# A change to a kernel

A Trainium2 kernel in raw Bass. Each change is traced through the code before it is run; then its result is given, and at the end why.

## The inputs

From the reference program:

~~~python
D_MODEL = 1024
BATCH = 1
SEQ = 512
DEPTH = 2
N_MEM = 256
EPS = 1e-6
SC_WIDTH = D_MODEL // 2
SC_GROUPS = 8
CONV_K = 3
POOL_WIDTH = D_MODEL // 2
POOL_WINDOWS = (2, 4, 8, 16)
POOL_GROUP = POOL_WIDTH // len(POOL_WINDOWS)
EVEN_IN = 3 * SC_WIDTH + POOL_WIDTH
EVEN_MIX = SC_WIDTH + POOL_WIDTH
ML_HEADS = 4
ML_HEAD_DIM = 128
ML_WIDTH = ML_HEADS * ML_HEAD_DIM
ML_CHUNK = 64
MLA_HEADS = 8
QK_NOPE = 64
QK_ROPE = 32
V_DIM = 64
Q_LORA = 384
KV_LORA = 256
MLA_WIDTH = MLA_HEADS * V_DIM
Q_BLOCK = 128
ROPE_THETA = 10000.0
ODD_SIZES = (ML_WIDTH, ML_WIDTH, ML_WIDTH, ML_WIDTH, 2 * ML_HEADS, Q_LORA, KV_LORA, QK_ROPE)
ODD_SPLIT = tuple(int(v) for v in np.cumsum(ODD_SIZES)[:-1])
ODD_IN = sum(ODD_SIZES)
ODD_MIX = ML_WIDTH + MLA_WIDTH
XA_HEADS = 4
XA_HEAD_DIM = 128
XA_WIDTH = XA_HEADS * XA_HEAD_DIM
FFN_HIDDEN = ((8 * D_MODEL + 3 * 256 - 1) // (3 * 256)) * 256
N_EVEN = (DEPTH + 1) // 2
N_ODD = DEPTH // 2
D_MIX = D_MODEL
N_DIRS = 2
DN_HEADS = 4
DN_DK = 128
def setup_inputs(seed=0):
    out = dict(first_inputs(seed))
    for name, value in second_inputs(seed + 1).items():
        if name != "x":
            out[name + "_2"] = value
    return out
def setup_inputs(seed=0):
    import zlib
    import numpy as np
    out = dict(_drawn_inputs(seed))
    spreads = {}
    factors = {'norm_xattn_g': 4.639,
     'mem_norm_g': 3.179,
     'od_q_norm_g': 8.0,
     'od_kv_norm_g': 6.548,
     'ffn1_norm_2': 3.444,
     'dn_norm_2': 19.439,
     'hy_f_freq_2': 8.0,
     'hy_norm_2': 13.217,
     'ffn2_norm_2': 5.882,
     'final_norm_2': 8.42}
    for name, (base, spread) in spreads.items():
        noise = np.random.default_rng([zlib.crc32(name.encode()), seed]).standard_normal(out[name].shape)
        drawn = base * np.exp(spread * noise) if base else spread * noise
        out[name] = __import__('jax').numpy.asarray(drawn.astype(out[name].dtype))
    for name, factor in factors.items():
        out[name] = (out[name] * factor).astype(out[name].dtype)
    return out
~~~

## The kernel

This version passes the check below. Parts that the changes do not touch are left out, as marked.

~~~python
from contextlib import ExitStack
import numpy as np
import concourse.bass as bass
from concourse import mybir
ALU = mybir.AluOpType
ACT = mybir.ActivationFunctionType
AX = mybir.AxisListType
F32 = mybir.dt.float32
F32R = mybir.dt.float32r
P = 128
S = 512
TC = S // P
# ... lines 13 to 19 left out
EVEN_ORDER = [3, 2, 1, 0]
# ... lines 21 to 39 left out
        self.nb, self.kc, self.upb, self.bpu = nb, kc, upb, bpu
        self.layer, self.step = layer, step
        self.first = first
        self.hold = hold
        self.half = half
# ... lines 45 to 51 left out
def linear(name, nblocks, kc, upb=1, bpu=1, out="fm", **kw):
# ... lines 53 to 102 left out
    for st in stages:
        st.reader = reader
        if st.kind == "norm" and st.src == "X":
            reader = st
        st.plain = plain
        st.late = st.kind == "norm" and st.src == "X"
        st.fused = st.gain == "ffn1n0"
        st.own, st.early, st.turned = st.n, 0, 0
        plain += st.kind == "latent"
        if st.kind in ("norm", "rms"):
# ... lines 113 to 125 left out
        st.opens = st.kind == "linear" and prev is not None and prev.late
# ... lines 127 to 130 left out
        elif st.kind not in ("silu_qk", "rope", "net", "prep"):
# ... lines 132 to 134 left out
        st.next_unit = u
        st.u0, st.b0, st.h0, st.nrm, st.ffn = u, b, h, norms, ffns
        st.sq0, st.su0, st.sa0 = squared, summed, added
        st.paired = st.kind in ("norm", "rms") and st.src in ("X", "HY")
        st.alone = st.late and st.own == st.n
        st.nth = seen.get(st.kind, 0)
# ... lines 141 to 163 left out
    for n, st in enumerate([st for st in stages if st.frees]):
        st.nth_free, st.frees.freed_by = n, st
    hyenas = [st for st in stages if st.kind == "norm" and st.src == "HY"]
    for n, st in enumerate(hyenas):
        st.nrm_hy = n
        joined = stages[stages.index(st) + 1]
        joined.joins = st
        st.joined_by = joined
    for st in stages:
        st.n_blocks = b
        st.last = st.kind == "linear" and st.u0 + st.nu == u
# ... lines 175 to 179 left out
def units_plain(w, kc=None):
    kc = w.shape[0] // P
# ... lines 182 to 192 left out
def pack_weights(t, stages):
    even = [c * P for c in EVEN_ORDER]
    units = []
    for st in stages:
# ... lines 197 to 350 left out
def const_columns():
# ... lines 352 to 364 left out
    half = 16
    freq = (np.float32(10000.0) ** (-np.arange(half, dtype=np.float32) / np.float32(half))).astype(np.float32)
    parts = {"ident": ident, "invcnt": invcnt.reshape(P, -1), "mask": mask, "tri": tri, "rot": rot, "freq": freq[idx % half][:, None]}
# ... lines 368 to 372 left out
def build(nc, wall, xT, memT, params, consts, pos, poolw, params2, consts2, feats, decays, mats, filters, out):
# ... lines 374 to 379 left out
    with ctx:
        top = [(nc.sbuf_base + 255) // 256 * 256]
        def place(name, shape, dt=F32, at=None):
            size = 4 * int(np.prod(shape[1:]))
            size = (size + 31) // 32 * 32
            where = top[0] if at is None else at
            if at is None:
# ... lines 387 to 397 left out
        def sem(name):
            return ctx.enter_context(nc.semaphore(name))
# ... lines 400 to 414 left out
        T = place("T", [P, 2, S])
# ... lines 416 to 488 left out
        ACC = ctx.enter_context(nc.psum_tensor("ACC", [P, 4, S], F32))
        MIX = ctx.enter_context(nc.psum_tensor("MIX", [P, 4, S], F32))
# ... lines 491 to 626 left out
        kf_sp = sem("kf_sp")
        kf_ev = sem("kf_ev")
        kf_out = [sem(f"kf_out{i}") for i in range(2)]
        kf_back = [sem(f"kf_back{i}") for i in range(2)]
        kf_k = sem("kf_k")
        hy_so = sem("hy_so")
# ... lines 633 to 638 stand in the diff
        hy_y = sem("hy_y")
        hy_z = sem("hy_z")
        ml_scale = sem("ml_scale")
        def periods(eng, st, body):
            n = -(-st.nb // (2 * st.bpu))
            lo = 1 if st.opens else 0
# ... lines 645 to 668 left out
        follows_cross = lambda st: st.norm is not None and st.norm.feeder in crossed
# ... lines 670 to 675 left out
        for st in stages:
# ... lines 677 to 685 left out
        unrolled = lambda st: st.out == "even" or st.name in ("od_rest", "kv_nope", "kv_v")
        def blocks_back(eng, p, d):
            for b in range(4):
                rows = slice(32 * b, 32 * b + 32)
                src = blocks_out.rearrange("(d b p m) r x -> d b p r m x", d=2, b=4, p=2)[d, b, p]
                eng.dma_start((XI, XIT)[d][rows, d, 8 * p:8 * p + 8, rows], src).then_inc(solved_landed[p], 16)
        def cell_columns(k, heads):
            return (LN[:, k, :] if k else LN0[:]).rearrange("p (c h) -> p c h", c=TC)[:, :, heads[0]:heads[-1] + 1]
        def head_sums(h):
            return MIX[:, 2, :] if h < 3 else ACC[:, 3 if after_cells % 2 == 0 else 0, :]
# ... lines 696 to 701 stand in the diff
        def causal_turned(kc):
            return [MIX[:, 0, :], MIX[:, 1, 0:384], MIX[:, 0, 0:256], MIX[:, 1, 384:512]][kc]
        def done_after(st, i, j):
            n, add = unit_of(st, i, (j // st.bpu + 1) * st.upb)
            return n + add
# ... lines 707 to 742 left out
        BX = put("BX", [P, 32, 32])
# ... lines 744 to 751 left out
        ZS = put("ZS", [P, 2, 4, S])
# ... lines 753 to 758 left out
        ZT = place("ZT", [P, 4, S], at=raw_at + 4 * 16 * S)
# ... lines 760 to 766 left out
        FWK = place("FWK", [P, 2, 2, 2, 256], at=raw_at + 4 * (8 + 8 + 4) * S)
# ... lines 768 to 779 left out
        def _(sp):
# ... lines 781 to 786 left out
            def load(st, i, j):
# ... lines 788 to 793 left out
                cols = unit_tiles[n] * P
                sp.dma_start(RAW[n % 2][:, 0:cols], wall[bass.ds(n + add, 1), :, 0:cols])\
                    .then_inc(w_landed[n % 2], 16)
            for st in stages:
                if st.kind == "delta":
                    L = st.layer
                    for h in range(4):
                        sp.wait_ge(dn_at, 4 * L + h + 1)
                        for b in range(4):
                            rows = slice(32 * b, 32 * b + 32)
# ... lines 804 to 825 left out
        def _(pool):
# ... lines 827 to 831 left out
            for st in stages:
# ... lines 833 to 839 left out
                if st.kind == "delta":
                    l = st.layer
                    pool.wait_ge(block_done, st.b0)
                    pool.dma_start(FWK[:].rearrange("p a b c d -> p (a b c d)"), mats[:, 0:2048]).then_inc(kf_fwd, 16)
# ... lines 844 to 866 left out
                    pool.dma_start(FWK[:].rearrange("p a b c d -> p (a b c d)"), mats[:, 0:2048]).then_inc(hy_m, 16)
# ... lines 868 to 892 left out
        def _(pe):
            def three(out_ap, wh, wl, hh, hl, first, last):
                pe.matmul(out_ap, wh, hh, start=first, stop=False)
                pe.matmul(out_ap, wh, hl, start=False, stop=False)
                return pe.matmul(out_ap, wl, hh, start=False, stop=last)
            def keep_clock(bank, n):
                for _ in range(n):
                    pe.matmul(bank[:, 0:P], ONES[:], ONES[:], start=True, stop=True)
            def pe_linear(st):
# ... lines 902 to 904 left out
                def period(i):
# ... lines 906 to 913 left out
                    for j in in_period(st, i):
# ... lines 915 to 922 left out
                        for q in range(st.upb):
# ... lines 924 to 931 left out
                            if first_unit is False and isinstance(i, int) and n + add == 1:
# ... lines 933 to 973 left out
                            else:
                                for m in range(1 if st.half and isinstance(i, int) and i * bpp + j == st.nb - 1 else 2):
                                    if second_block and m == 1 and not st.norm.fused and not follows_cross(st):
                                        sum_paired(st.norm) if st.norm.alone else late_scale(st.norm)
                                    for k in ks:
# ... lines 979 to 982 left out
                                        if m == 0 and src_h is HH and not st.whole:
                                            pe.wait_ge(h_ready, st.hin + k + 1)
                                        if m == 0 and src_h is HIDH:
# ... lines 986 to 1007 left out
                        if st.out == "even" and (i, j) == (2, 0):
                            memory_sums()
                        if st.out == "even" and (i, j) == (3, 0):
# ... lines 1011 to 1016 left out
            def joined_opening(st, norm):
                def products(j, ms, ks):
                    bank, slot = 2 * ((st.b0 + j) % 2), (st.u0 + j) % 2
                    for k in ks:
                        for m in ms:
                            c0 = (2 * k + m) * P
                            last = three(ACC[:, bank + m, :], WH[slot][:, c0:c0 + P], WL[slot][:, c0:c0 + P], HH[:, k, :], HL[:, k, :],
# ... lines 1024 to 1040 left out
            def cells_opening(st):
                cell = st.hall - 4
                def products(j, ms, ks):
                    bank, slot = 2 * ((st.b0 + j) % 2), (st.u0 + j) % 2
                    for k in ks:
                        for m in ms:
                            c0 = (2 * k + m) * P
                            last = three(ACC[:, bank + m, :], WH[slot][:, c0:c0 + P], WL[slot][:, c0:c0 + P], HH[:, k, :], HL[:, k, :],
# ... lines 1049 to 1213 left out
            def pe_delta(st):
# ... lines 1215 to 1228 left out
                def products(h):
                    if h:
                        pe.wait_ge(dn_at, 4 * L + h)
                    for c in range(TC):
                        cs = slice(c * P, c * P + P)
                        mm = pe.matmul(ACC[:, 2 + c // 2, 256 * (c % 2):256 * (c % 2) + 256], DQ[:, 4 + h, cs],
                                       DQ[:, h:h + 5:4, cs], start=True, stop=True)
# ... lines 1236 to 1245 left out
                def joined(d, lev):
                    w = (32, 64)[lev]
                    return [(slice(o + w * d, o + w * d + w), slice(o + w - w * d, o + 2 * w - w * d)) for o in ((0, 64), (0,))[lev]]
                def columns(c, rows):
                    return slice(c * P + rows.start, c * P + rows.stop)
# ... lines 1251 to 1322 left out
                def output(p, s):
# ... lines 1324 to 1326 left out
                    if s:
                        for d in range(2):
                            for a in range(2):
                                h, b, cs = 2 * p + a, 2 * d + a, slice(at[d] * P, at[d] * P + P)
                                qe = E1[:, h, cs] if d == 0 else DQ[:, h, cs]
                                pe.matmul(MIX[:, 2 + a, cs], ST[:, (s - 1) % 2, b, :], qe, start=False, stop=False, skip_group_check=True)
                    pe.wait_ge(dn_ub, 8 * L + 4 * p + s + 1)
                    for d in range(2):
                        for a in range(2):
                            h, b, cs = 2 * p + a, 2 * d + a, slice(at[d] * P, at[d] * P + P)
                            mm = pe.matmul(MIX[:, 2 + a, cs], UB[:, b, :], AT[:, h, d, at[d], :], start=(s == 0 and d == 0),
# ... lines 1338 to 1340 left out
                def filters_made(o, q):
                    p, kc = q // 2, q % 2
                    bank = (ACC[:, 0:2], MIX[:, 2:4], MIX[:, 0:2], ACC[:, 2:4])[q]
# ... lines 1344 to 1352 left out
                    first = 1 + p + 2 * P * kc
                    for k in range(2):
                        mm = pe.matmul(bank[:, k, :], HD[:, first:first + 2 * P - 1:2], WF[:, o, k, :], start=True, stop=True)
                    mm.then_inc(kf_f, 1)
                def filter_spectrum(o, fc):
                    bank = (ACC, MIX)[fc]
# ... lines 1359 to 1362 left out
                    for cs in range(2):
                        for p in range(2):
                            for kc in range(2):
                                q = 2 * p + kc
                                src = FS0[:, cs, q, :] if o == 0 else FS1[:, q, :] if cs == 0 else (FS1A, FS1B)[q // 2][:, q % 2, :]
                                mm = pe.matmul(bank[:, 2 * cs + p, :], FWK[:, cs, p, kc, fc * P:fc * P + P], src,
# ... lines 1369 to 1451 left out
                def signal_turned(half):
                    for q in (2 * half, 2 * half + 1):
                        p, kc = q // 2, q % 2
                        for m in range(4):
                            first = p + 2 * P * kc
                            mm = pe.transpose(ACC[:, q, m * P:m * P + P], HY[:, m, first:first + 2 * P - 1:2], ident)
                    mm.then_inc(hy_zt, 1)
                def signal_spectrum(fc, p, css):
                    bank = (ACC, MIX)[fc]
                    for cs in css:
                        for kc in range(2):
                            mm = pe.matmul(bank[:, 2 * cs + p, :], FWK[:, cs, p, kc, fc * P:fc * P + P], ZT[:, 2 * p + kc, :],
# ... lines 1464 to 1481 left out
                pe.wait_ge(hy_ztc, 4 * L + 2)
                pe.wait_ge(hy_m, 16 * (L + 1))
                signal_spectrum(0, 1, (0, 1)).then_inc(hy_so, 1)
                pe.wait_ge(dn_oc, 4 * L + 4)
                head_scales(1, MIX[:, 0:2])
                signal_spectrum(0, 0, (0, 1)).then_inc(hy_sp, 1)
                signal_spectrum(1, 1, (1,))
                pe.wait_ge(t_ready, st.h0 + 4)
                signal_spectrum(1, 1, (0,)).then_inc(hy_so, 1)
                signal_spectrum(1, 0, (0, 1)).then_inc(hy_sp, 1)
# ... lines 1492 to 1501 left out
            def pe_hyena(st):
                L = st.layer
                def next_spectrum(n):
                    for m in range(4):
                        pe.wait_ge(hy_z, 8 * L + m + 1)
                        for q in (2, 3, 0, 1):
                            first = q // 2 + 2 * P * (q % 2)
# ... lines 1509 to 1527 stand in the diff
                            for p in range(2):
                                for cs in range(2):
                                    mm = pe.matmul(ACC[:, m, 256 * p:256 * p + 256], ZS[:, fc, 2 * p + cs, m * P:m * P + P],
                                                   INV[:, cs, p, fc, :], start=(fc == cs == p == 0), stop=(fc == 1 and cs == 1),
                                                   skip_group_check=True)
# ... lines 1533 to 1538 left out
            def pe_mla(st):
# ... lines 1540 to 1571 left out
                def output(h):
# ... lines 1573 to 1575 left out
                    rows = slice(64 * (h % 2), 64 * (h % 2) + 64)
# ... lines 1577 to 1645 left out
            for st in stages:
                {"linear": pe_linear, "norm": pe_norm, "rms": pe_norm, "mem": lambda st: None, "latent": lambda st: None,
                 "even": pe_even, "xattn": pe_xattn, "rope": lambda st: None, "mla": pe_mla, "mlstm": pe_mlstm,
                 "net": pe_net, "prep": pe_prep, "silu_qk": lambda st: None, "delta": pe_delta, "hyena": pe_hyena}[st.kind](st)
        @block.scalar
        def _(act):
            step = Steps(act, act_step)
            def split_hi(n, add, i, st=None):
# ... lines 1654 to 1658 left out
                cols = unit_columns(n, add, st)
                act.activation(WH[n % 2][:, 0:cols], RAW[n % 2][:, 0:cols], ACT.Copy).then_inc(w_hi, 1)
            def act_linear(st):
                def period(i):
                    for j in in_period(st, i):
                        b = i * (2 * st.bpu) + (st.b0 + j)
                        pair = (st.b0 + j) % 2
                        for q in range(st.upb):
                            if st.bpu == 1 or j % st.bpu == 0:
# ... lines 1668 to 1671 left out
                                if st.half and isinstance(i, int) and i == j == 0:
# ... lines 1673 to 1709 left out
                        if st.out == "nope":
                            act.wait_ge(unit_done, done_after(st, i, j))
                            dst = DEST[st.dest][0:64, 4 * j:4 * j + 4, :].rearrange("p (m e) n -> p m e n", e=2)
                            act.activation(dst[:, :, 1, :], ACC[64:128, 2 * pair:2 * pair + 2, :], ACT.Copy).then_inc(nope_copied, 1)
# ... lines 1714 to 1716 left out
                        if st.out in ("conv5", "conv3"):
                            act.wait_ge(block_done, b + 1)
                            for m in range(2):
                                ch = i * 4 + (2 * (st.first + j) + m)
                                dst = DEST[st.dest][:, bass.ds(ch, 1), :].rearrange("p a n -> p (a n)")
                                if st.out == "conv5":
                                    a = act.activation(dst, CVT[:, j, m, :], ACT.Copy,
# ... lines 1724 to 1729 left out
                        if st.out == "even" and j == 0:
# ... lines 1731 to 1733 left out
                            act.activation(EV_GC[:], ACC[:, 2 * pair, :], ACT.Copy).then_inc(ev_gc, 1)
# ... lines 1735 to 1739 left out
            def hi_chunks(h0, dests, width=S, first=0):
                for c, d in list(enumerate(dests))[first:]:
                    act.wait_ge(t_ready, h0 + c + 1)
                    act.activation(HH[:, d, 0:width], T[:, (h0 + c) % 2, 0:width], ACT.Copy).then_inc(h_hi, 1)
            def late_hi(st, first, end):
# ... lines 1745 to 1751 left out
                for c in range(first, end):
# ... lines 1753 to 1756 left out
                    if st.b0 == 0 and c == 2:
                        act.wait_ge(w_landed[0], 16)
                        act.activation(WH[0][:, 8 * P:], RAW[0][:, 8 * P:], ACT.Copy).then_inc(w_hi, 1)
                    act.activation(HH[:, slot_of(st, c), :], X[:, c, :], ACT.Copy, scale=gain_of(st, c)).then_inc(h_hi, 1)
# ... lines 1761 to 1772 left out
            def act_squares(st, first=None, end=None):
# ... lines 1774 to 1779 left out
                if st.paired:
                    for k in range((st.n - st.own) // 2 if first is None else first, st.n // 2 if end is None else end):
# ... lines 1782 to 1813 left out
            def act_even(st):
                act.wait_ge(unit_done, st.u0)
                for c in range(4):
                    act.wait_ge(block_done, st.b0 - 6 + 2 * c)
                    act.activation(HH[:, c, :], EV_YA[:, c, :], ACT.Copy).then_inc(h_hi, 1)
                hi_chunks(st.h0, range(8), first=4)
# ... lines 1820 to 1841 left out
            def copy_turned(st, h):
# ... lines 1843 to 1846 left out
                act.activation(XPT[:, h % 2, :, :], MIX[:, 0:2, :], ACT.Copy).then_inc(xs_copied, 1)
            def act_mem(st):
                act.wait_ge(mem_dve, 3)
                for c in range(KD):
                    act.wait_ge(slot_free, 7 * st.freed_by.nth_free + c // 2 + 1)
                    act.activation(mem_part(HH, c), MEM[:, c, :], ACT.Copy, scale=par(st.gain, c)).then_inc(h_hi, 1)
# ... lines 1853 to 1866 left out
            def act_latent(st):
                act.wait_ge(unit_done, st.next_unit)
                act.wait_ge(norm_done, st.plain + 1)
                for c in range(5):
                    act.activation(HH[:, c, :], OZ[:, c, :], ACT.Copy).then_inc(h_hi, 1)
            def memory_squares():
                act.wait_ge(side_landed, MEM_IN)
                for half in range(2):
                    a = act.activation(MSQ[:, 4 * half:4 * half + 4, :], MEM[:, 4 * half:4 * half + 4, :], ACT.Square)
# ... lines 1876 to 1914 left out
            def act_delta(st):
# ... lines 1916 to 1927 left out
                def copy_tokens(h):
# ... lines 1929 to 1931 left out
                    act.activation(DQ[:, 4 + h:9 + h:4, :], MIX[:, 0:2, :], ACT.Copy).then_inc(dn_kv, 1)
                def grown_keys(p, a):
# ... lines 1934 to 1938 left out
                    for d in range(2):
                        for c in range(TC):
                            k = act.activation(KG[:, a, d, c, :], DQ[:, 4 + h, c * P:c * P + P], ACT.Copy, scale=EG[:, d, c, h:h + 1])
                    k.then_inc(dn_kgd, 1)
                def copy_left(p, a, lev):
                    act.wait_ge(dn_y, 8 * L + 4 * p + 2 * lev + a + 1)
                    act.activation(YS[:, a].rearrange("p d c n -> p d (c n)"), ACC[:, 2 * a:2 * a + 2, :], ACT.Copy).then_inc(dn_yc, 1)
                def copy_keys(p, a):
                    act.wait_ge(dn_uw, 4 * L + 2 * p + a + 1)
                    act.activation(WT[:, 2 * p + a].rearrange("p d c n -> p d (c n)"), ACC[:, 2 * a:2 * a + 2, :], ACT.Copy,
                                   scale=-1.0).then_inc(dn_wt, 1)
                def copy_values(p, s):
# ... lines 1951 to 1955 left out
                    act.activation(SQ[:, 0, :], MIX[:, 0, :], ACT.Copy).then_inc(dn_ub, 1)
                def copy_out(p):
                    act.wait_ge(dn_o, 2 * L + p + 1)
                    for a in range(2):
                        act.activation(DQ[:, 8 + 2 * p + a, :], MIX[:, 2 + a, :], ACT.Copy).then_inc(dn_oc, 1)
                def keep_spectrum(o, fc):
                    act.wait_ge(kf_sp, 4 * L + 2 * o + fc + 1)
                    for i in range(2):
                        if o or fc:
                            act.wait_ge(kf_out[i], 64 * L + 16 * (2 * o + fc))
                        act.activation((SQ, T)[i][:], (ACC, MIX)[fc][:, 2 * i:2 * i + 2, :], ACT.Copy).then_inc(kf_ev, 1)
# ... lines 1967 to 2002 left out
                def head_hi(h):
                    act.wait_ge(t_ready, st.h0 + h + 1)
                    act.activation(HH[:, h, :], DQ[:, 8 + h, :], ACT.Copy).then_inc(h_hi, 1)
                def copy_signal(half):
                    act.wait_ge(hy_zt, 4 * L + 2 - half)
                    act.activation(ZT[:, 2 * half:2 * half + 2, :], ACC[:, 2 * half:2 * half + 2, :], ACT.Copy).then_inc(hy_ztc, 1)
# ... lines 2009 to 2034 left out
            def act_hyena(st):
                L = st.layer
                for o in range(2):
                    n = 2 * L + o
                    if o:
                        for half in (1, 0):
# ... lines 2041 to 2052 stand in the diff
                if st.step == 0:
                    return
                act.wait_ge(angle_ready, 2)
                act.activation(SIN[:], ANG[:, 2, :], ACT.Sin)
                act.activation(COS[:], ANG[:, 3, :], ACT.Sin).then_inc(rope_act, 1)
            def key_roped():
                act.wait_ge(rope_done, 1)
                act.activation(KM[64:96, :, :], SQ[0:32, 0, :].unsqueeze(1).to_broadcast([32, 8, S]), ACT.Copy).then_inc(rope_act, 1)
            def query_roped(m):
                act.wait_ge(rope_done, m + 2)
                for j in range(4):
                    a = act.activation(QM[64:96, 4 * m + j, :], QR[32 * j:32 * j + 32, m, :], ACT.Copy)
                a.then_inc(rope_act, 1)
            def act_mla(st):
                act.wait_ge(ml_columns, 1)
                act.activation(LA[:].rearrange("p a b -> p (a b)"), MIX[:, 3, 0:16], ACT.Copy)
# ... lines 2069 to 2090 left out
            def copy_causal(h, part):
# ... lines 2092 to 2095 left out
                act.activation(MPT[:, at:at + (512, 512, 256)[part]], MIX[:, (0, 1, 0)[part], 0:(512, 512, 256)[part]], ACT.Copy)\
                    .then_inc(ma_copied, 1)
            def act_mlstm(st):
# ... lines 2099 to 2120 left out
                hi_chunks(st.h0, range(4), first=2)
# ... lines 2122 to 2127 left out
            act.activation(PRE[:], ONES[:, 0:1], ACT.Copy)
            act.wait_ge(half_landed, 16)
            act.activation(WH[0][:, 0:8 * P], RAW[0][:, 0:8 * P], ACT.Copy).then_inc(half_hi, 1)
            for st in stages:
                {"linear": act_linear, "norm": act_norm, "rms": act_rms, "mem": act_mem, "latent": act_latent,
                 "even": act_even, "xattn": act_xattn, "rope": act_rope, "mla": act_mla, "mlstm": act_mlstm,
                 "net": act_net, "prep": act_prep, "silu_qk": act_silu_qk, "delta": act_delta, "hyena": act_hyena}[st.kind](st)
        @block.vector
        def _(v):
            step = Steps(v, dve_step)
            fin = Steps(v, fin_step)
            def split_lo(n, add, i, st=None):
                v.wait_ge(w_hi, n + add + 1)
                cols = unit_columns(n, add, st)
                v.tensor_tensor(WL[n % 2][:, 0:cols], RAW[n % 2][:, 0:cols], WH[n % 2][:, 0:cols], ALU.subtract).then_inc(w_lo, 1)
            def dve_linear(st):
                per = {"ffn": 2, "even": 7, "conv5": 14, "conv3": 6}.get(st.out, 0)
# ... lines 2145 to 2157 left out
                def period(i):
                    if not (st.opens and isinstance(i, int) and i == 0) and not unrolled(st):
                        step.n = i * per + n0
                    for j in in_period(st, i):
                        b = i * (2 * st.bpu) + (st.b0 + j)
                        pair = (st.b0 + j) % 2
                        for q in range(st.upb):
                            if st.bpu == 1 or j % st.bpu == 0:
# ... lines 2166 to 2168 left out
                                if st.half and isinstance(i, int) and i == j == 0:
# ... lines 2170 to 2200 left out
                        off = i * (2 * st.bpu) + (j + (st.first if st.out == "fm" else 0))
                        if st.out in ("conv5", "conv3"):
                            taps = (0, 1, 3, 4) if st.out == "conv5" else (0, 2)
                            mid = 2 if st.out == "conv5" else 1
                            cv = i * 2 + (12 * st.layer + (6 if st.out == "conv3" else 0) + st.first + j + 1)
# ... lines 2206 to 2210 left out
                            for k in taps:
                                for m in range(2):
                                    ch = i * 4 + (2 * (st.first + j) + m)
                                    sh = k - mid
                                    to = slice(max(0, -sh), S - max(0, sh))
                                    fr = slice(max(0, sh), S - max(0, -sh))
# ... lines 2217 to 2224 left out
                        elif st.out == "fm" and st.half and isinstance(off, int) and off == st.nb - 1:
# ... lines 2226 to 2265 left out
                        elif st.out == "ffn":
# ... lines 2267 to 2276 left out
                            v.tensor_tensor(HIDL[:, bass.ds(off, 1), :], T[:, j:j + 1, :], HIDH[:, bass.ds(off, 1), :],
                                            ALU.subtract).then_inc(hid_ready, 1)
# ... lines 2279 to 2281 left out
                        elif st.out == "even" and j == 0:
# ... lines 2283 to 2296 left out
                        elif st.out == "even":
# ... lines 2298 to 2312 left out
            def chunks(h0, n, produce, dests, width=S):
                for c in range(n + 1):
# ... lines 2315 to 2318 left out
                    if c:
                        v.wait_ge(h_hi, h0 + c)
                        v.tensor_tensor(HL[:, dests[c - 1], 0:width], T[:, (h0 + c - 1) % 2, 0:width],
                                        HH[:, dests[c - 1], 0:width], ALU.subtract).then_inc(h_ready, 1)
# ... lines 2323 to 2359 left out
            def late_chunks(st, first, end):
                for c in range(first, end):
                    if st.b0 == 0 and c == 2:
                        v.wait_ge(w_hi, 1)
                        v.tensor_tensor(WL[0][:, 8 * P:], RAW[0][:, 8 * P:], WH[0][:, 8 * P:], ALU.subtract).then_inc(w_lo, 1)
# ... lines 2365 to 2367 left out
                    v.scalar_tensor_tensor(HL[:, slot_of(st, c), :], X[:, c, :], gain_of(st, c), HH[:, slot_of(st, c), :], ALU.mult, ALU.subtract)\
                        .then_inc(h_ready, 1)
            def scaled_squares(first, end):
                for c in range(first, end):
# ... lines 2372 to 2415 left out
            def pooled_values(at):
# ... lines 2417 to 2427 left out
                v.tensor_tensor(EV_PD[:, at, 0:16], EV_PD[:, at, 0:16], EV_XB[:, at, 0:16], ALU.subtract).then_inc(pooled, 1)
# ... lines 2429 to 2463 left out
            def dve_latent(st):
                for c in range(5):
                    v.wait_ge(h_hi, st.h0 + c + 1)
                    v.tensor_tensor(HL[:, c, :], OZ[:, c, :], HH[:, c, :], ALU.subtract).then_inc(h_ready, 1)
# ... lines 2468 to 2473 left out
            def dve_even(st):
                v.wait_ge(block_done, st.b0)
                def lo(c):
                    v.wait_ge(h_hi, st.h0 + c + 1)
                    src = EV_YA[:, c, :] if c < 4 else T[:, (st.h0 + c) % 2, :]
                    v.tensor_tensor(HL[:, c, :], src, HH[:, c, :], ALU.subtract).then_inc(h_ready, 1)
# ... lines 2480 to 2496 left out
            def dve_xattn(st):
# ... lines 2498 to 2515 left out
                def lo(c):
                    v.wait_ge(h_hi, st.h0 + c + 1)
                    v.tensor_tensor(HL[:, c, :], T[:, (st.h0 + c) % 2, :], HH[:, c, :], ALU.subtract).then_inc(h_ready, 1)
# ... lines 2519 to 2533 left out
            def dve_rope(st):
# ... lines 2535 to 2538 left out
                for dst, quarter in [((2, 0.0), (3, 0.25))[st.step]]:
                    step(v.tensor_scalar(ANG[:, 1, :], ANG[:, 0, :], TURN, quarter, ALU.mult, ALU.add))
                    step(v.tensor_scalar(ANG[:, 1, :], ANG[:, 1, :], ROUND, None, ALU.add))
                    step(v.tensor_scalar(ANG[:, 1, :], ANG[:, 1, :], ROUND, None, ALU.subtract))
# ... lines 2543 to 2560 left out
            def dve_mla(st):
# ... lines 2562 to 2579 left out
                def pair_lo(c):
                    v.wait_ge(h_hi, st.h0 + c + 1)
                    v.tensor_tensor(HL[:, 4 + c, :], T[:, (st.h0 + c) % 2, :], HH[:, 4 + c, :], ALU.subtract).then_inc(h_ready, 1)
# ... lines 2583 to 2594 left out
            def dve_mlstm(st):
                v4 = lambda ap: ap.rearrange("p (a b) -> p a b", a=TC)
                v.wait_ge(ml_acts, 3)
                def statistics(part, heads):
                    v.wait_ge(ml_ssq, heads[-1] + 1)
                    cols = lambda k: cell_columns(k, heads)
# ... lines 2601 to 2603 left out
                    step(v.tensor_copy(cols(1), den))
                    step(v.scalar_tensor_tensor(cols(1), cols(1), -1.0, cols(1), ALU.mult, ALU.max))
                    step(v.tensor_tensor(cols(1), cols(1), cols(0), ALU.max))
                    step(v.reciprocal(cols(4), cols(1)))
                    step(v.tensor_tensor(cols(5), cols(4), cols(4), ALU.mult))
                    step(v.tensor_tensor(cols(5), cols(5), ssq, ALU.mult))
                    v.tensor_scalar(cols(2), cols(5), 1.0 / P, EPS, ALU.mult, ALU.add).then_inc(ml_var, 1)
                    v.wait_ge(ml_root, part + 1)
                    newton(cols(6), cols(2), cols(3), cols(7), cols(5))
                    step(v.tensor_tensor(cols(6), cols(6), cols(4), ALU.mult))
# ... lines 2614 to 2647 left out
            def out_head(st, h):
# ... lines 2649 to 2653 left out
                v.tensor_tensor(HL[:, h, :], T[:, (st.h0 + h) % 2, :], HH[:, h, :], ALU.subtract).then_inc(h_ready, 1)
            def dve_prep(st):
# ... lines 2656 to 2682 left out
                if st.step == 5:
# ... lines 2684 to 2692 left out
                    step(v.tensor_tensor(GT[:, 1], GT[:, 2], GT[:, 0], ALU.subtract))
                    for d in range(2):
                        a = v.tensor_tensor(GT[:, 8, d], GT[:, 0, d], dch(GL[:, 6])[:, d], ALU.subtract)
                    a.then_inc(dn_gc, 1)
            def dve_delta(st):
# ... lines 2698 to 2704 left out
                def differences(h):
                    sums = ACC[:, 0:2, :] if h % 2 == 0 else MIX[:, 2:4, :]
                    v.wait_ge(dn_gb, 4 * L + h + 1)
                    step(v.tensor_tensor(DT[:, h], both(sums), over(GB, h), ALU.subtract))
# ... lines 2709 to 2714 left out
                def decayed_filters(o, q):
                    bank = (ACC[:, 0:2], MIX[:, 2:4], MIX[:, 0:2], ACC[:, 2:4])[q]
                    v.wait_ge(kf_f, 8 * L + 4 * o + q + 1)
                    if o == 0:
                        v.tensor_tensor(FS0[:, :, q, :], bank, DEC[:, q:q + 1, :].to_broadcast([P, 2, S]), ALU.mult).then_inc(kf_fd, 1)
                    else:
                        v.tensor_tensor(FS1[:, q, :], bank[:, 0, :], DEC[:, q, :], ALU.mult)
                        v.tensor_tensor((FS1A, FS1B)[q // 2][:, q % 2, :], bank[:, 1, :], DEC[:, q, :], ALU.mult).then_inc(kf_fd, 1)
                def solve_blocks():
# ... lines 2724 to 2726 left out
                    for j in range(31):
# ... lines 2728 to 2731 left out
                        done = v.tensor_tensor(BX[:, j + 1:32, 0:n], BX[:, j + 1:32, 0:n], tmp, ALU.subtract)
                        if j < 30:
                            step(done)
                    done.then_inc(blocks_solved, 1)
                def turn_blocks(p):
                    v.wait_ge(solved_landed[p], 128 * (L + 1))
                    v.wait_ge(kf_sp, 4 * L + 4)
                    for h in (2 * p, 2 * p + 1):
                        m = slice(TC * h, TC * h + TC)
                        v.transpose(XIT[:, 0, m].rearrange("p c n -> p (c n)"), XI[:, 0, m].rearrange("p c n -> p (c n)"))
                        v.transpose(XI[:, 1, m].rearrange("p c n -> p (c n)"), XIT[:, 1, m].rearrange("p c n -> p (c n)")).then_inc(dn_xt, 1)
                def corner(tile, a, h, d, rows, cols):
                    return v.tensor_scalar(tile[rows, d, TC * h:TC * h + TC, cols],
                                           ACC[rows, 2 * a + d, :].rearrange("p (c n) -> p c n", c=TC)[:, :, cols], -1.0, None, ALU.mult)
                def keep_right(p, a):
                    v.wait_ge(dn_t, 12 * L + 6 * p + a + 1)
                    h = 2 * p + a
                    for o in (0, 64):
                        corner(XI, a, h, 0, slice(o + 32, o + 64), slice(o, o + 32))
                        k = corner(XI, a, h, 1, slice(o, o + 32), slice(o + 32, o + 64))
                    k.then_inc(dn_tc, 1)
                def keep_turned(p, a):
                    v.wait_ge(dn_t, 12 * L + 6 * p + 2 + a + 1)
                    h = 2 * p + a
                    for o in (0, 64):
                        corner(XIT, a, h, 0, slice(o, o + 32), slice(o + 32, o + 64))
                        k = corner(XIT, a, h, 1, slice(o + 32, o + 64), slice(o, o + 32))
                    k.then_inc(dn_tc, 1)
                def keep_last(p, a):
                    v.wait_ge(dn_t, 12 * L + 6 * p + 4 + a + 1)
                    h = 2 * p + a
                    corner(XIT, a, h, 0, slice(0, 64), slice(64, 128))
                    corner(XIT, a, h, 1, slice(64, 128), slice(0, 64)).then_inc(dn_tc, 1)
# ... lines 2765 to 2819 left out
                def norm_sums(p, sums):
                    w = slice(8 * p, 8 * p + 8)
# ... lines 2822 to 2824 left out
                def norm_scale(p):
                    w = slice(8 * p, 8 * p + 8)
# ... lines 2827 to 2838 left out
                def low(h):
                    v.wait_ge(h_hi, st.h0 + h + 1)
                    v.tensor_tensor(HL[:, h, :], DQ[:, 8 + h, :], HH[:, h, :], ALU.subtract).then_inc(h_ready, 1)
# ... lines 2842 to 2868 left out
            def filter_differences(o, fc):
                return v.tensor_tensor(KS[:, fc, 1:4:2, :], KR[o][:, fc, 0:4:2, :], KR[o][:, fc, 1:4:2, :], ALU.subtract)
            def dve_net(st):
# ... lines 2872 to 2877 left out
                step(v.tensor_scalar(a, MIX[0:64, 1, :], PAR2[0:64, p0 + i:p0 + i + 1], PAR2[0:64, p0 + 3:p0 + 4], ALU.add, ALU.mult))
                step(v.tensor_scalar(b, a, TURN, ROUND, ALU.mult, ALU.add))
                step(v.tensor_scalar(b, b, ROUND, None, ALU.subtract))
                step(v.scalar_tensor_tensor(a, b, -PI2[0], a, ALU.mult, ALU.add))
                step(v.scalar_tensor_tensor(a, b, -PI2[1], a, ALU.mult, ALU.add))
                step(v.scalar_tensor_tensor(a, b, -PI2[2], a, ALU.mult, ALU.add))
# ... lines 2884 to 2900 stand in the diff
                        step(v.tensor_tensor(y[:, 0:2], pt[:, 0:2], pt[:, 2:4], ALU.subtract))
                        step(v.tensor_tensor(swapped(PT2[:]), swapped(ZS[:, fc]), swapped(KS[:, fc])[:, ::-1], ALU.mult))
                        step(v.tensor_tensor(y[:, 2:4], pt[:, 0:2], pt[:, 2:4], ALU.add))
                        v.tensor_tensor(z[:, 0:2], y[:, 0:4:2], y[:, 1:4:2], ALU.add)
                        v.tensor_tensor(z[:, 2:4], y[:, 0:4:2], y[:, 1:4:2], ALU.subtract).then_inc(hy_a, 1)
                for o in range(2):
                    n = 2 * L + o
                    if o:
                        v.wait_ge(kf_back[1], 16 * (L + 1))
                        for fc in range(2):
                            filter_sums(1, fc)
                            last = filter_differences(1, fc)
# ... lines 2913 to 2920 stand in the diff
                        v.wait_ge(hy_y, 4 * n + at + 1)
                        y = ACC[:, m, :].rearrange("p (two t) -> p t two", two=2)
                        z = HY[:, m, :].rearrange("p (t two) -> p t two", two=2)
                        step(v.scalar_tensor_tensor(z, z, par(f"skip{L}", 4 * o + m), y, ALU.mult, ALU.add))
                        v.tensor_tensor(HY[:, m, :], HY[:, m, :], HY[:, 4 + 4 * o + m, :], ALU.mult).then_inc(hy_z, 1)
                split_lo(st.next_unit + 1, 0, 0)
# ... lines 2927 to 2937 left out
            v.tensor_tensor(WL[0][:, 0:8 * P], RAW[0][:, 0:8 * P], WH[0][:, 0:8 * P], ALU.subtract).then_inc(half_lo, 1)
            for st in stages:
                {"linear": dve_linear, "norm": dve_norm, "rms": dve_rms, "mem": lambda st: None, "latent": dve_latent,
                 "even": dve_even, "xattn": dve_xattn, "rope": dve_rope, "mla": dve_mla, "mlstm": dve_mlstm,
# ... lines 2942 to 2969 left out
~~~

## The check

Each version is built for the chip and then run in the instruction-level simulator with its race detector on. The run must end, and the outputs must be finite and agree with the reference within bounds. A version can fail by a data race, a semaphore race, a deadlock, NaN or inf, wrong values, a read of memory that it has not written, or a refusal by the build. The simulator fills memory that was never written with NaN and refuses most reads of bytes that still belong to an earlier tile.

## Change 1, to the kernel above

~~~diff
--- before.py
+++ after.py
@@ -633,6 +633,8 @@
         hy_sp = sem("hy_sp")
         hy_odd = sem("hy_odd")
         hy_spd = sem("hy_spd")
+        hy_half = sem("hy_half")
+        hy_halfodd = sem("hy_halfodd")
         hy_zt = sem("hy_zt")
         hy_ztc = sem("hy_ztc")
         hy_a = sem("hy_a")
@@ -696,6 +698,9 @@
         def bank_order(st, n):
             turned = n % 2 and hyena_out[st.layer].b0 % 2
             return (2, 3, 0, 1) if turned else (0, 1, 2, 3)
+        def half_columns(st, n, half):
+            first = P * bank_order(st, n)[2 * half]
+            return slice(first, first + 2 * P)
         def causal_scores(h):
             one, two = 2 * (h % 2), 2 * (h % 2) + 1
             return [ACC[:, two, 384:512], MIX[:, 2, 0:256], ACC[:, two, 0:384], ACC[:, one, :]]
@@ -1509,19 +1514,28 @@
                             mm = pe.transpose(MIX[:, q, m * P:m * P + P], HY[:, m, first:first + 2 * P - 1:2], ident)
                             if m == 3 and q % 2:
                                 mm.then_inc(hy_zt, 1)
-                    for fc, bank in ((0, ACC), (1, MIX)):
+                    for half in range(2):
+                        cols = half_columns(st, n, half)
                         for p in (1, 0):
-                            pe.wait_ge(hy_ztc, 4 * L + 4 if fc else 4 * L + 4 - p)
+                            pe.wait_ge(hy_ztc, 4 * L + 4 - p)
                             for cs in range(2):
                                 for kc in range(2):
-                                    mm = pe.matmul(bank[:, 2 * cs + p, :], FWK[:, cs, p, kc, fc * P:fc * P + P],
-                                                   ZT[:, 2 * p + kc, :], start=(kc == 0), stop=(kc == 1))
-                            mm.then_inc((hy_sp, hy_so)[p], 1)
+                                    mm = pe.matmul(ACC[:, 2 * cs + p, cols], FWK[:, cs, p, kc, 0:P],
+                                                   ZT[:, 2 * p + kc, cols], start=(kc == 0), stop=(kc == 1))
+                            mm.then_inc((hy_sp, hy_so)[p] if half else hy_half, 1)
+                    for p in (1, 0):
+                        for cs in range(2):
+                            for kc in range(2):
+                                mm = pe.matmul(MIX[:, 2 * cs + p, :], FWK[:, cs, p, kc, P:2 * P],
+                                               ZT[:, 2 * p + kc, :], start=(kc == 0), stop=(kc == 1))
+                        mm.then_inc((hy_sp, hy_so)[p], 1)
                 def inverse(n):
                     for fc in range(2):
                         if fc:
                             pe.wait_ge(hy_spd, 2 * n + fc + 1)
                             keep_clock(MIX[:, 0, :], 8)
+                        if n % 2 and fc == 0:
+                            pe.wait_ge(hy_spd, 2 * n + 1)
                         for at, m in enumerate(bank_order(st, n)):
                             if at % 2 == 0:
                                 pe.wait_ge(hy_a, 4 * n + 2 * fc + at // 2 + 1)
@@ -2041,12 +2055,18 @@
                             act.wait_ge(hy_zt, 4 * L + 4 - half)
                             act.activation(ZT[:, 2 * half:2 * half + 2, :], MIX[:, 2 * half:2 * half + 2, :], ACT.Copy).then_inc(hy_ztc, 1)
                     for fc, bank in ((0, ACC), (1, MIX)):
-                        act.wait_ge(hy_so, 2 * n + fc + 1)
-                        if 2 * n + fc:
-                            act.wait_ge(hy_spd, 2 * n + fc)
-                        for cs in range(2):
-                            odd = act.activation(T[:, cs, :], bank[:, 2 * cs + 1, :], ACT.Copy)
-                        odd.then_inc(hy_odd, 1)
+                        halves = o == 1 and fc == 0
+                        for half in range(2 if halves else 1):
+                            if halves and half == 0:
+                                act.wait_ge(hy_half, 2 * L + 1)
+                            else:
+                                act.wait_ge(hy_so, 2 * n + fc + 1)
+                            if 2 * n + fc and half == 0:
+                                act.wait_ge(hy_spd, 2 * n + fc)
+                            cols = half_columns(st, n, half) if halves else slice(0, S)
+                            for cs in range(2):
+                                odd = act.activation(T[:, cs, cols], bank[:, 2 * cs + 1, cols], ACT.Copy)
+                            odd.then_inc(hy_halfodd if halves and half == 0 else hy_odd, 1)
                 split_hi(st.next_unit, 0, 0)
                 split_hi(st.next_unit + 1, 0, 0)
             def act_rope(st):
@@ -2884,17 +2904,24 @@
                 v.tensor_scalar(a, a, PI_IN, -PI_IN, ALU.min, ALU.max).then_inc(hy_arg, 1)
             def dve_hyena(st):
                 L = st.layer
-                def combine(n, fc):
+                def combine(n, fc, cols=slice(0, S), first=False):
                     bank = (ACC, MIX)[fc]
-                    v.wait_ge(hy_odd, 2 * n + fc + 1)
-                    v.wait_ge(hy_sp, 2 * n + fc + 1)
-                    v.tensor_tensor(ZS[:, fc, 0:4:2, :], bank[:, 0:4:2, :], T[:], ALU.add)
-                    v.tensor_tensor(ZS[:, fc, 1:4:2, :], bank[:, 0:4:2, :], T[:], ALU.subtract).then_inc(hy_spd, 1)
-                    v.wait_ge(hy_spd, 2 * n + fc + 1)
-                def multiply(n, fc):
-                    for half in range(2):
-                        first = P * bank_order(st, n)[2 * half]
-                        cols = slice(first, first + 2 * P)
+                    if first:
+                        v.wait_ge(hy_halfodd, L + 1)
+                        v.wait_ge(hy_half, 2 * L + 2)
+                    else:
+                        v.wait_ge(hy_odd, 2 * n + fc + 1)
+                        v.wait_ge(hy_sp, 2 * n + fc + 1)
+                    v.tensor_tensor(ZS[:, fc, 0:4:2, cols], bank[:, 0:4:2, cols], T[:, :, cols], ALU.add)
+                    done = v.tensor_tensor(ZS[:, fc, 1:4:2, cols], bank[:, 0:4:2, cols], T[:, :, cols], ALU.subtract)
+                    if first:
+                        step(done)
+                    else:
+                        done.then_inc(hy_spd, 1)
+                        v.wait_ge(hy_spd, 2 * n + fc + 1)
+                def multiply(n, fc, halves=(0, 1)):
+                    for half in halves:
+                        cols = half_columns(st, n, half)
                         swapped = lambda t: t.rearrange("p (a b) n -> p a b n", a=2)[:, :, :, cols]
                         z, k, pt, y = ZS[:, fc, :, cols], KS[:, fc, :, cols], PT2[:, :, cols], YT[:, :, cols]
                         step(v.tensor_tensor(pt, z, k, ALU.mult))
@@ -2913,8 +2940,13 @@
                         last.then_inc(kf_k, 1)
                         v.wait_ge(kf_k, n + 1)
                     for fc in range(2):
-                        combine(n, fc)
-                        multiply(n, fc)
+                        if o == 1 and fc == 0:
+                            for half in range(2):
+                                combine(n, fc, half_columns(st, n, half), half == 0)
+                                multiply(n, fc, (half,))
+                        else:
+                            combine(n, fc)
+                            multiply(n, fc)
                     if o:
                         split_lo(st.next_unit, 0, 0)
                     for at, m in enumerate(bank_order(st, n)):
~~~

### Trace

1. Hunks in order.
 - Semaphores: `hy_half` and `hy_halfodd` are added.
 - Helper: `half_columns` gives 256 columns, either 0:256 or 256:512, chosen by `bank_order`.
 - PE `next_spectrum`: the fc 0 product into ACC banks 0 to 3 is split into two column halves. The first half posts to `hy_half`, the second to `hy_so`/`hy_sp`. The MIX product follows without its own `hy_ztc` wait.
 - PE `inverse`: for odd n and fc 0, a wait `hy_spd >= 2n+1` is added.
 - ACT `act_hyena`: for o=1, fc=0 the copy ACC banks 1,3 -> T is done in halves, the first posting `hy_halfodd`, the second `hy_odd`.
 - DVE `combine`/`multiply`: these take columns. For o=1, fc=0 they run as combine half 0, multiply half 0, combine half 1, multiply half 1, touching ACC, T, ZS, KS, PT2, YT.

2. Columns. `bank_order` is (0,1,2,3) or (2,3,0,1). `P * bank_order(...)[2*half]` is then 0, 256 or 256, 0. The two halves cover 0:512 once, with no overlap and no overrun. Each fp32 product stays in one 2 KiB bank, so the operands are legal.

3. Semaphore counts, layer 0, n=1. PE half 0 gives `hy_half` 1 after p=1 and 2 after p=0. ACT waits `2 * L + 1` = 1, which means the odd banks are ready. DVE waits `2 * L + 2` = 2, which means the even banks are ready. For L=1 the values are 3 and 4. `hy_halfodd` goes to 1, then 2, and DVE waits `L + 1`. These agree.

4. Old semaphores. `hy_so` and `hy_sp` each still get one increment from ACC (half 1) and one from MIX, so `2 * n + fc + 1` is met at 3 and 4 for n=1. `hy_odd` gets one for fc 0, from half 1, and one for fc 1. `hy_spd` gets one from the second combine. All four totals stay as before.

5. Can the chain deadlock? ACT half 0 waits `hy_spd` 2n = 2, which n=0 supplied. DVE half 0 needs `hy_halfodd` and `hy_half`; DVE half 1 needs `hy_odd` 3, from an ACT half that needs only `hy_so` 3. PE half 1 waits on no consumer. The new `inverse` wait needs `hy_spd` 3, posted by DVE's half 1 combine, and that combine does not need `inverse`. No cycle forms.

6. Removed wait: MIX fc 1 used `hy_ztc >= 4L+4`. The p=0 pass of the half loop waits `4 * L + 4 - p` = 4L+4 on the same queue beforehand, so ACT has finished reading the turned signal from MIX before the MIX product starts. That closes on the wait in the half loop.

7. Does half 1's `start=(kc == 0)` spoil half 0? `first_mm` clears bits over the whole bank but keeps the data, and half 0's two-product group in that bank is already finished. No later accumulation relies on those bits, so the values are intact.

8. T and ZS. ACT half 1 writes T in the other columns while DVE reads half 0's columns: disjoint SBUF bytes. T half 0 is rewritten at fc 1 only after `hy_spd` 2n+1, posted after both combines on DVE. In `combine`, `step(done)` orders the ZS writes before `multiply` reads them in the first half; the second uses `hy_spd`. KS is guarded by `kf_k`.

9. ACC in half 0: what may PE do while ACT reads? After `hy_half` = 1, ACT runs `act.activation(T[:, cs, cols], bank[:, 2 * cs + 1, cols], ACT.Copy)` on ACC banks 1 and 3. PE's stream goes on with half 0, p=0 (banks 0, 2), then half 1, p=1: `pe.matmul(ACC[:, 2 * cs + p, cols], ...)` into banks 1 and 3. Its only wait is `pe.wait_ge(hy_ztc, 4 * L + 4 - p)`, at 4L+3, already met. Nothing in that loop waits for `hy_halfodd`. A PE write and an ACT read of bank 1, over all 128 partitions, are unordered, although the columns differ.

10. The same question for the even banks. DVE starts `v.tensor_tensor(ZS[:, fc, 0:4:2, cols], bank[:, 0:4:2, cols], ...)` after `hy_half` = 2 and `hy_halfodd` = 1, reading ACC banks 0 and 2. PE then runs half 1, p=1 (four products), then half 1, p=0 into banks 0 and 2. No wait on any DVE semaphore stands before those writes. DVE makes two passes, each over 2 x 256 columns, so overlap is easily reached. The point of the change is precisely to overlap half 0's consumers with half 1's products.

11. Do disjoint columns rescue this? The Trainium skill's PSUM page says they do not: a TensorE write and a ScalarE or VectorE access in one bank and 32-partition quadrant at once collide even at disjoint columns, and guarding must go by bank, not address. All four quadrants are shared here.

12. Contrast with the old order: `hy_so` came after the full odd banks, and PE went next to even ACC banks, then MIX, so consumers never shared a bank with PE. The transposes into MIX likewise signal only after a bank pair is complete.

13. `inverse`: with fc 0, PE writes ACC after `hy_a` of the first half, while DVE's second combine may still read all of ACC. The added `pe.wait_ge(hy_spd, 2 * n + 1)` precedes those writes and closes that place. ACT's half 1 reads are covered too, since that combine waits `hy_odd`. The ACC guard is present here and absent inside `next_spectrum`.

14. Weighing: counts, columns, T, ZS and the removed wait hold. What remains is the half 1 product writing ACC banks 1,3 and 0,2 while ACT and DVE read half 0 of those banks with no order. It is met first at layer 0, n=1. The forecast is a PSUM bank conflict reported as a data race; the remaining doubt is whether the detector judges by bank or only by bytes.

Verdict before the run: it fails with a data race (chance of passing: 20 in 100).

### Result

The version failed with a data race.

~~~text
PsumBankConflict: PSUM bank conflict (core 0): Activation READ(ACC) and the earlier PE WRITE(ACC) both use PSUM bank 1, partitions 0-31, and nothing orders them: the earlier instruction is PE instruction #8982 and engine Activation is only synchronized with PE instructions through #8976.
Prior Instruction I-8883 :  PE Matmult out=[dt.float32@ACC_set+512:[[2048, 128], [1, 256]]] in=[dt.float32@ZT_138_set+1536:[[2048, 128], [1, 256]], dt.float32@FWK_145_set+768:[[2048, 128], [1, 128]]] start_tensor_calc=False stop_tensor_calc=True tile_size=(128, 128) tile_position=(0, 0) 
Current Instruction I-15189 : ACT Activation wait:S[hy_spd]>=2 out=[dt.float32@T_63_set+256:[[1024, 128], [1, 256]]] in=[dt.float32@ACC_set+768:[[2048, 128], [1, 256]], 0, 1, 0] func=ActivationFunctionType.Copy 
~~~

## Trying a fix

Step 9 found this: PE's ACC+512 is bank 1, columns 0:256, the half 1 product with cs 0, kc 1. Activation's ACC+768 is columns 256:512, the half 0 copy, its hy_spd>=2 giving n=1. One wait after DVE's half 0 combine also mends step 10's even banks.

~~~diff
--- before.py
+++ after.py
@@ -1516,4 +1516,6 @@
                                 mm.then_inc(hy_zt, 1)
                     for half in range(2):
+                        if half:
+                            pe.wait_ge(hy_halfodd, 2 * L + 2)
                         cols = half_columns(st, n, half)
                         for p in (1, 0):
@@ -2908,5 +2910,5 @@
                     bank = (ACC, MIX)[fc]
                     if first:
-                        v.wait_ge(hy_halfodd, L + 1)
+                        v.wait_ge(hy_halfodd, 2 * L + 1)
                         v.wait_ge(hy_half, 2 * L + 2)
                     else:
@@ -2916,5 +2918,6 @@
                     done = v.tensor_tensor(ZS[:, fc, 1:4:2, cols], bank[:, 0:4:2, cols], T[:, :, cols], ALU.subtract)
                     if first:
-                        step(done)
+                        done.then_inc(hy_halfodd, 1)
+                        v.wait_ge(hy_halfodd, 2 * L + 2)
                     else:
                         done.then_inc(hy_spd, 1)
~~~

`hy_halfodd` now rises twice a layer: ACT's copy gives 2L+1, then DVE's half 0 combine, which waited for it, gives 2L+2. PE's half 1 writes wait for that, so both readers are done; ACT's next increment comes after PE's wait. No semaphore is added. Half 0 needs no half 1 product, so no printed cycle forms. Doubts are two engines raising one semaphore and a left-out Pool wait behind `kf_back`. Chance of passing: 83 in 100.

The patched version passed the check.

The pass confirms that ordering half 1 after the ACT copy and DVE combine of half 0 ends the conflict; no run tested the even banks alone, and the patched version was not run on a chip. It cures the fault with more order than needed: the products with p=1 could start at `2 * L + 1`. It gives up their overlap with that combine, but `multiply` of half 0 may still overlap half 1.

## Why change 1 failed

The rule, in both the message and the Trainium skill's PSUM page, is that accesses by two engines must be ordered by bank and 32-partition quadrant, not by address. Before the change, ACT's copy waited for `hy_so` after whole odd banks, and PE went on to other banks.

A chip would be harmed when the accesses overlap: the page reports error 1004, with wrong data mostly read, even at disjoint columns.

The trace in hindsight. The forecast before the first run was right. Step 9 decided it, and step 11 supplied the bank rule; the message settles step 14's doubt whether the detector judges by bank or by bytes.

Step 13 is false in "DVE's second combine may still read all of ACC": that combine reads `bank[:, 0:4:2, cols]`, banks 0 and 2, in 256 columns each. Its conclusion, that the `hy_spd` wait covers the place, holds.

Step 10's DVE pair on banks 0 and 2 is a second exposure of the same fault. The failing run stopped before it. In the patched version the same PE wait orders those writes after DVE's half 0 reads.

To carry over. When a PSUM product is split into column halves so that readers start on the first half early, check that the second half's matmuls either write other banks, or other quadrants of the bank, than those being read or wait for the readers. Disjoint columns of one bank give no protection in the same quadrants.
